# Loading the second block's input-projection weights into the two-slot ring as two half-slot transfers, with matching counts for the split into high and low parts

A Trainium2 kernel in raw Bass, reviewed for correctness before it was run.

## The reference

~~~python
import math
import jax, jax.numpy as jnp
from jax import lax
import numpy as np
D_MODEL = 1024
BATCH = 1
SEQ = 512
DEPTH = 1
CTX_LEN = 256
GRID_W = 64
D_MIX = D_MODEL
D_CONV = D_MIX // 2
D_RWKV = D_MIX - D_CONV
RWKV_HEAD = 64
RWKV_HEADS = D_RWKV // RWKV_HEAD
W_LORA = 64
A_LORA = 64
G_LORA = 128
N_DIR = 2
D_FF = ((8 * D_MODEL // 3 + 127) // 128) * 128
PROJ = 3 * D_CONV + 3 * D_RWKV + W_LORA + A_LORA + G_LORA
RMS_EPS = 1e-6
GN_EPS = 64e-5
DECAY_SCALE = math.exp(-0.5)
def rms_norm(x, g):
    xf = x.astype(jnp.float32)
    y = xf * lax.rsqrt(jnp.mean(xf * xf, axis=-1, keepdims=True) + RMS_EPS)
    return (y * g.astype(jnp.float32)).astype(x.dtype)
def modulate(h, shift, scale):
    return h * (1 + scale) + shift
def split_proj(p):
    sizes = (D_CONV, D_CONV, D_CONV, D_RWKV, D_RWKV, D_RWKV, W_LORA, A_LORA, G_LORA)
    idx = [int(i) for i in np.cumsum(sizes)[:-1]]
    return jnp.split(p, idx, axis=-1)
def shortconv1d(u, w):
    up = jnp.pad(u, ((0, 0), (1, 1), (0, 0)))
    return up[:, :-2] * w[0] + up[:, 1:-1] * w[1] + up[:, 2:] * w[2]
def dwconv_grid(u, w, b, rows, cols):
    bsz, t, ch = u.shape
    img = u.reshape(bsz, rows, cols, ch)
    out = lax.conv_general_dilated(img, w[:, :, None, :].astype(u.dtype), (1, 1), "SAME",
                                   dimension_numbers=("NHWC", "HWIO", "NHWC"),
                                   feature_group_count=ch)
    return out.reshape(bsz, t, ch) + b
def to_heads(t):
    return t.astype(jnp.float32).reshape(t.shape[0], t.shape[1], RWKV_HEADS, RWKV_HEAD)
def wkv_scan(state0, r, decay, kk, b, v, k, reverse):
    def step(S, inp):
        r_t, w_t, kk_t, b_t, v_t, k_t = inp
        sa = jnp.einsum("bhvk,bhk->bhv", S, kk_t)
        S = (S * w_t[:, :, None, :] - sa[..., None] * b_t[:, :, None, :]
             + v_t[..., None] * k_t[:, :, None, :])
        return S, jnp.einsum("bhvk,bhk->bhv", S, r_t)
    xs = tuple(jnp.swapaxes(t, 0, 1) for t in (r, decay, kk, b, v, k))
    S, ys = lax.scan(step, state0, xs, reverse=reverse)
    return S, jnp.swapaxes(ys, 0, 1)
def rwkv_scans(r, k, v, w_lo, a_lo, lp, init):
    kk = to_heads(k * lp["k_k"])
    kk = kk * lax.rsqrt(jnp.maximum(jnp.sum(kk * kk, axis=-1, keepdims=True), 1e-24))
    rh, vh = to_heads(r), to_heads(v)
    y_sum = None
    finals = []
    for d in range(N_DIR):
        decay = jnp.exp(-DECAY_SCALE * jax.nn.sigmoid(lp["w0"][d] + jnp.tanh(w_lo) @ lp["w_up"][d]))
        a = jax.nn.sigmoid(lp["a0"][d] + a_lo @ lp["a_up"][d])
        k_d = k * (1 + (a - 1) * lp["k_a"])
        state, y = wkv_scan(init[d], rh, to_heads(decay), kk, kk * to_heads(a), vh, to_heads(k_d),
                            reverse=(d == 1))
        y_sum = y if y_sum is None else y_sum + y
        finals.append(state)
    return y_sum, finals
def rwkv_output(y, r, k, v, g_lo, lp):
    bsz, t = y.shape[:2]
    mu = jnp.mean(y, axis=-1, keepdims=True)
    var = jnp.mean(jnp.square(y - mu), axis=-1, keepdims=True)
    yn = ((y - mu) * lax.rsqrt(var + GN_EPS)).reshape(bsz, t, D_RWKV) * lp["ln_g"] + lp["ln_b"]
    bonus = jnp.sum(to_heads(r) * to_heads(k) * lp["r_k"].astype(jnp.float32), axis=-1, keepdims=True) * to_heads(v)
    gate = jax.nn.sigmoid(g_lo) @ lp["g_up"]
    return ((yn + bonus.reshape(bsz, t, D_RWKV)) * gate).astype(r.dtype)
def mixer_block(h, lp, init, need_output):
    cb, cc, cx, r, k, v, w_lo, a_lo, g_lo = split_proj(h @ lp["w_in"])
    y, finals = rwkv_scans(r, k, v, w_lo, a_lo, lp, init)
    if not need_output:
        return None, finals
    y_conv = cb * shortconv1d(cc * cx, lp["conv_a_w"])
    y_rwkv = rwkv_output(y, r, k, v, g_lo, lp)
    return jnp.concatenate([y_conv, y_rwkv], axis=-1) @ lp["w_out"], finals
def conv_ffn(h, lp, rows, cols):
    gate, val = jnp.split(h @ lp["ffn_w_up"], 2, axis=-1)
    gate = dwconv_grid(gate, lp["ffn_conv_w"], lp["ffn_conv_b"], rows, cols)
    return (jax.nn.silu(gate) * val) @ lp["ffn_w_down"]
def first_inputs(seed: int = 0) -> dict:
    key = jax.random.key(seed)
    ks = jax.random.split(key, 32)
    L, D = DEPTH, D_MODEL
    def nrm(k, shape, s):
        return jax.random.normal(k, shape, jnp.float32) * s
    return {
        "x": nrm(ks[0], (BATCH, SEQ, D), 1.0),
        "c": nrm(ks[1], (BATCH, D), 1.0),
        "ctx": nrm(ks[2], (BATCH, CTX_LEN, D), 1.0),
        "c_ctx": nrm(ks[3], (D,), 1.0),
        "ada_w": nrm(ks[4], (L, D, 6 * D), 0.5 * D ** -0.5),
        "ada_b": nrm(ks[5], (L, 6 * D), 0.01),
        "norm1_g": 1.0 + nrm(ks[6], (L, D), 0.1),
        "norm2_g": 1.0 + nrm(ks[7], (L, D), 0.1),
        "w_in": nrm(ks[8], (L, D, PROJ), D ** -0.5),
        "conv_a_w": nrm(ks[9], (L, 3, D_CONV), 3 ** -0.5),
        "rw_w0": nrm(ks[10], (L, N_DIR, D_RWKV), 0.5),
        "rw_w_up": nrm(ks[11], (L, N_DIR, W_LORA, D_RWKV), 0.5 * W_LORA ** -0.5),
        "rw_a0": nrm(ks[12], (L, N_DIR, D_RWKV), 0.5),
        "rw_a_up": nrm(ks[13], (L, N_DIR, A_LORA, D_RWKV), 0.5 * A_LORA ** -0.5),
        "rw_k_k": 0.85 + nrm(ks[14], (L, D_RWKV), 0.05),
        "rw_k_a": 1.0 + nrm(ks[15], (L, D_RWKV), 0.05),
        "rw_r_k": nrm(ks[16], (L, RWKV_HEADS, RWKV_HEAD), 0.1),
        "rw_g_up": nrm(ks[17], (L, G_LORA, D_RWKV), G_LORA ** -0.5),
        "rw_ln_g": 1.0 + nrm(ks[18], (L, D_RWKV), 0.1),
        "rw_ln_b": nrm(ks[19], (L, D_RWKV), 0.01),
        "w_out": nrm(ks[20], (L, D_MIX, D), D_MIX ** -0.5),
        "ffn_w_up": nrm(ks[21], (L, D, 2 * D_FF), D ** -0.5),
        "ffn_conv_w": nrm(ks[22], (L, 3, 3, D_FF), 1.0 / 3.0),
        "ffn_conv_b": nrm(ks[23], (L, D_FF), 0.01),
        "ffn_w_down": nrm(ks[24], (L, D_FF, D), D_FF ** -0.5),
        "final_g": 1.0 + nrm(ks[25], (D,), 0.1),
    }
def first_block(x, c, ctx, c_ctx, ada_w, ada_b, norm1_g, norm2_g, w_in, conv_a_w,
              rw_w0, rw_w_up, rw_a0, rw_a_up, rw_k_k, rw_k_a, rw_r_k, rw_g_up, rw_ln_g, rw_ln_b,
              w_out, ffn_w_up, ffn_conv_w, ffn_conv_b, ffn_w_down, final_g):
    bsz = x.shape[0]
    rows = x.shape[1] // GRID_W
    zero_state = jnp.zeros((bsz, RWKV_HEADS, RWKV_HEAD, RWKV_HEAD), jnp.float32)
    for l in range(DEPTH):
        last = l == DEPTH - 1
        lp = {
            "w_in": w_in[l], "conv_a_w": conv_a_w[l], "w0": rw_w0[l], "w_up": rw_w_up[l],
            "a0": rw_a0[l], "a_up": rw_a_up[l], "k_k": rw_k_k[l], "k_a": rw_k_a[l],
            "r_k": rw_r_k[l], "g_up": rw_g_up[l], "ln_g": rw_ln_g[l], "ln_b": rw_ln_b[l],
            "w_out": w_out[l], "ffn_w_up": ffn_w_up[l], "ffn_conv_w": ffn_conv_w[l],
            "ffn_conv_b": ffn_conv_b[l], "ffn_w_down": ffn_w_down[l],
        }
        mod = jax.nn.silu(c) @ ada_w[l] + ada_b[l]
        sh1, sc1, g1, sh2, sc2, g2 = [m[:, None, :] for m in jnp.split(mod, 6, axis=-1)]
        csh1, csc1, cg1, csh2, csc2, cg2 = jnp.split(jax.nn.silu(c_ctx) @ ada_w[l] + ada_b[l], 6, axis=-1)
        hc = modulate(rms_norm(ctx, norm1_g[l]), csh1, csc1)
        out_c, ctx_states = mixer_block(hc, lp, (zero_state, zero_state), not last)
        hx = modulate(rms_norm(x, norm1_g[l]), sh1, sc1)
        out_x, _ = mixer_block(hx, lp, ctx_states, True)
        x = x + g1 * out_x
        hx = modulate(rms_norm(x, norm2_g[l]), sh2, sc2)
        x = x + g2 * conv_ffn(hx, lp, rows, GRID_W)
        if not last:
            ctx = ctx + cg1 * out_c
            hc = modulate(rms_norm(ctx, norm2_g[l]), csh2, csc2)
            ctx = ctx + cg2 * conv_ffn(hc, lp, 1, ctx.shape[1])
    return rms_norm(x, final_g)
MIX_WIDTH = D_MODEL
HG_HEADS = 4
HG_DK = 128
HG_DV = 128
HG_KEY_WIDTH = HG_HEADS * HG_DK
HG_VAL_WIDTH = HG_HEADS * HG_DV
HG_CHUNK = 64
ATT_HEADS = 8
ATT_KV_HEADS = 2
ATT_GROUP = ATT_HEADS // ATT_KV_HEADS
ATT_HD = 64
ATT_Q_WIDTH = ATT_HEADS * ATT_HD
ATT_KV_WIDTH = ATT_KV_HEADS * ATT_HD
WINDOW = 128
ATT_BLOCK = 128
HG_COLS = 2 * HG_KEY_WIDTH + 2 * HG_VAL_WIDTH
ATT_COLS = ATT_Q_WIDTH + 2 * ATT_KV_WIDTH
IN_COLS = HG_COLS + ATT_COLS
D_FF_2 = 2816
CONV_W = 3
EPS = 1e-6
def rmsnorm(x, w, eps=EPS):
    xf = x.astype(jnp.float32)
    inv = lax.rsqrt(jnp.mean(xf * xf, axis=-1, keepdims=True) + eps)
    return (xf * inv * w.astype(jnp.float32)).astype(x.dtype)
def hgrn2_chunkwise(q, k, v, log_f):
    B, S, H, DK = q.shape
    DV = v.shape[-1]
    n = S // HG_CHUNK
    def to_chunks(a):
        return a.astype(jnp.float32).reshape(B, n, HG_CHUNK, H, a.shape[-1]).transpose(1, 0, 3, 2, 4)
    qc, kc, vc, gc = to_chunks(q), to_chunks(k), to_chunks(v), to_chunks(log_f)
    causal = jnp.tril(jnp.ones((HG_CHUNK, HG_CHUNK), dtype=bool))[:, :, None]
    def step(state, inp):
        qi, ki, vi, gi = inp
        b = jnp.cumsum(gi, axis=2)
        rel = b[:, :, :, None, :] - b[:, :, None, :, :]
        decay = jnp.exp(jnp.where(causal, rel, -jnp.inf))
        scores = jnp.einsum('bhtk,bhsk,bhtsk->bhts', qi, ki, decay)
        intra = jnp.einsum('bhts,bhsv->bhtv', scores, vi)
        inter = jnp.einsum('bhtk,bhkv->bhtv', qi * jnp.exp(b), state)
        b_last = b[:, :, -1:, :]
        new_state = state * jnp.exp(b_last)[:, :, 0, :, None] + jnp.einsum(
            'bhsk,bhsv->bhkv', ki * jnp.exp(b_last - b), vi)
        return new_state, intra + inter
    state0 = jnp.zeros((B, H, DK, DV), jnp.float32)
    _, out = lax.scan(step, state0, (qc, kc, vc, gc))
    return out.transpose(1, 0, 3, 2, 4).reshape(B, S, H, DV)
def sliding_window_attention_with_sinks(q, k, v, sinks):
    B, S = q.shape[0], q.shape[1]
    nb = S // ATT_BLOCK
    scale = 1.0 / math.sqrt(ATT_HD)
    qb = q.astype(jnp.float32).reshape(B, nb, ATT_BLOCK, ATT_KV_HEADS, ATT_GROUP, ATT_HD)
    def band_keys(a):
        ap = jnp.pad(a.astype(jnp.float32), ((0, 0), (ATT_BLOCK, 0), (0, 0), (0, 0)))
        ap = ap.reshape(B, nb + 1, ATT_BLOCK, ATT_KV_HEADS, ATT_HD)
        return jnp.concatenate([ap[:, :-1], ap[:, 1:]], axis=2)
    kb, vb = band_keys(k), band_keys(v)
    scores = jnp.einsum('bnqhgd,bnkhd->bnhgqk', qb, kb) * scale
    qi = jnp.arange(ATT_BLOCK)[:, None]
    kj = jnp.arange(2 * ATT_BLOCK)[None, :]
    dist = qi + ATT_BLOCK - kj
    band = (dist >= 0) & (dist < WINDOW)
    key_pos = jnp.arange(nb)[:, None] * ATT_BLOCK + jnp.arange(2 * ATT_BLOCK)[None, :] - ATT_BLOCK
    mask = band[None] & (key_pos >= 0)[:, None, :]
    scores = jnp.where(mask[None, :, None, None], scores, -jnp.inf)
    sink = sinks.astype(jnp.float32).reshape(ATT_KV_HEADS, ATT_GROUP)[None, None, :, :, None, None]
    m = jnp.maximum(jnp.max(scores, axis=-1, keepdims=True), sink)
    p = jnp.exp(scores - m)
    denom = jnp.sum(p, axis=-1, keepdims=True) + jnp.exp(sink - m)
    out = jnp.einsum('bnhgqk,bnkhd->bnqhgd', p / denom, vb)
    return out.reshape(B, S, ATT_HEADS * ATT_HD)
def causal_depthwise_conv(a, w, b):
    C = a.shape[-1]
    y = lax.conv_general_dilated(
        a, w[:, None, :].astype(a.dtype), window_strides=(1,), padding=[(CONV_W - 1, 0)],
        dimension_numbers=('NWC', 'WIO', 'NWC'), feature_group_count=C)
    return y + b.astype(a.dtype)
def second_inputs(seed: int = 0) -> dict:
    key = jax.random.key(seed)
    ks = jax.random.split(key, 16)
    f32 = jnp.float32
    nrm = lambda k, shape, s: jax.random.normal(k, shape, f32) * s
    return {
        "x": jax.random.normal(ks[0], (BATCH, SEQ, D_MODEL), f32),
        "norm_mix_w": 1.0 + nrm(ks[1], (DEPTH, D_MODEL), 0.02),
        "w_in": nrm(ks[2], (DEPTH, D_MODEL, IN_COLS), D_MODEL ** -0.5),
        "b_attn": nrm(ks[3], (DEPTH, ATT_COLS), 0.02),
        "lb_logits": nrm(ks[4], (DEPTH + 1, HG_KEY_WIDTH), 0.1),
        "hg_norm_w": 1.0 + nrm(ks[5], (DEPTH, HG_DV), 0.02),
        "sinks": nrm(ks[6], (DEPTH, ATT_HEADS), 0.5),
        "w_out": nrm(ks[7], (DEPTH, MIX_WIDTH, D_MODEL), MIX_WIDTH ** -0.5),
        "norm_ffn_w": 1.0 + nrm(ks[8], (DEPTH, D_MODEL), 0.02),
        "w_gate": nrm(ks[9], (DEPTH, D_MODEL, D_FF_2), D_MODEL ** -0.5),
        "w_up": nrm(ks[10], (DEPTH, D_MODEL, D_FF_2), D_MODEL ** -0.5),
        "conv_w": nrm(ks[11], (DEPTH, CONV_W, D_FF_2), CONV_W ** -0.5),
        "conv_b": nrm(ks[12], (DEPTH, D_FF_2), 0.02),
        "w_down": nrm(ks[13], (DEPTH, D_FF_2, D_MODEL), D_FF_2 ** -0.5),
        "final_norm_w": 1.0 + nrm(ks[14], (D_MODEL,), 0.02),
    }
def second_block(x, norm_mix_w, w_in, b_attn, lb_logits, hg_norm_w, sinks, w_out,
              norm_ffn_w, w_gate, w_up, conv_w, conv_b, w_down, final_norm_w):
    B, S, _ = x.shape
    lb_all = jnp.cumsum(jax.nn.softmax(lb_logits.astype(jnp.float32), axis=0), axis=0)[:DEPTH]
    h = x
    for l in range(DEPTH):
        u = rmsnorm(h, norm_mix_w[l])
        proj = u @ w_in[l]
        hq, hf, hi, hg, att = jnp.split(
            proj, [HG_KEY_WIDTH, 2 * HG_KEY_WIDTH, 2 * HG_KEY_WIDTH + HG_VAL_WIDTH, HG_COLS], axis=-1)
        lb = lb_all[l]
        f = lb + (1.0 - lb) * jax.nn.sigmoid(hf.astype(jnp.float32))
        log_f = jnp.log(f).reshape(B, S, HG_HEADS, HG_DK)
        k_hg = (1.0 - f).reshape(B, S, HG_HEADS, HG_DK)
        q_hg = hq.astype(jnp.float32).reshape(B, S, HG_HEADS, HG_DK) * (HG_DK ** -0.5)
        v_hg = hi.reshape(B, S, HG_HEADS, HG_DV)
        o_hg = hgrn2_chunkwise(q_hg, k_hg, v_hg, log_f)
        o_hg = rmsnorm(o_hg, hg_norm_w[l]).reshape(B, S, HG_VAL_WIDTH)
        o_hg = (o_hg * jax.nn.silu(hg.astype(jnp.float32))).astype(h.dtype)
        att = att + b_attn[l]
        aq, ak, av = jnp.split(att, [ATT_Q_WIDTH, ATT_Q_WIDTH + ATT_KV_WIDTH], axis=-1)
        o_att = sliding_window_attention_with_sinks(
            aq.reshape(B, S, ATT_HEADS, ATT_HD),
            ak.reshape(B, S, ATT_KV_HEADS, ATT_HD),
            av.reshape(B, S, ATT_KV_HEADS, ATT_HD),
            sinks[l]).astype(h.dtype)
        mix = jnp.concatenate([o_hg, o_att], axis=-1)
        h = h + mix @ w_out[l]
        v = rmsnorm(h, norm_ffn_w[l])
        gate = causal_depthwise_conv(v @ w_gate[l], conv_w[l], conv_b[l])
        h = h + (jax.nn.silu(gate) * (v @ w_up[l])) @ w_down[l]
    return rmsnorm(h, final_norm_w)
def setup_inputs(seed=0):
    out = dict(first_inputs(seed))
    for name, value in second_inputs(seed + 1).items():
        if name != "x":
            out[name + "_2"] = value
    return out
def reference(
    x, c, ctx, c_ctx, ada_w, ada_b, norm1_g, norm2_g, w_in, conv_a_w, rw_w0, rw_w_up, rw_a0,
    rw_a_up, rw_k_k, rw_k_a, rw_r_k, rw_g_up, rw_ln_g, rw_ln_b, w_out, ffn_w_up, ffn_conv_w,
    ffn_conv_b, ffn_w_down, final_g, norm_mix_w_2, w_in_2, b_attn_2, lb_logits_2, hg_norm_w_2,
    sinks_2, w_out_2, norm_ffn_w_2, w_gate_2, w_up_2, conv_w_2, conv_b_2, w_down_2,
    final_norm_w_2,
):
    x = first_block(
        x, c, ctx, c_ctx, ada_w, ada_b, norm1_g, norm2_g, w_in, conv_a_w, rw_w0, rw_w_up, rw_a0,
        rw_a_up, rw_k_k, rw_k_a, rw_r_k, rw_g_up, rw_ln_g, rw_ln_b, w_out, ffn_w_up, ffn_conv_w,
        ffn_conv_b, ffn_w_down, final_g,
    )
    return second_block(
        x, norm_mix_w_2, w_in_2, b_attn_2, lb_logits_2, hg_norm_w_2, sinks_2, w_out_2,
        norm_ffn_w_2, w_gate_2, w_up_2, conv_w_2, conv_b_2, w_down_2, final_norm_w_2,
    )
_drawn_inputs = setup_inputs
def setup_inputs(seed=0):
    import zlib
    import numpy as np
    out = dict(_drawn_inputs(seed))
    spreads = {}
    factors = {'ctx': 3.706,
     'c_ctx': 8.0,
     'rw_w_up': 3.573,
     'rw_k_k': 8.0,
     'rw_k_a': 5.677,
     'rw_ln_g': 3.886,
     'rw_ln_b': 8.0,
     'ffn_conv_b': 8.0,
     'b_attn_2': 3.978,
     'hg_norm_w_2': 5.973,
     'sinks_2': 8.0,
     'norm_ffn_w_2': 3.902,
     'conv_b_2': 5.795,
     'final_norm_w_2': 2.865}
    for name, (base, spread) in spreads.items():
        noise = np.random.default_rng([zlib.crc32(name.encode()), seed]).standard_normal(out[name].shape)
        drawn = base * np.exp(spread * noise) if base else spread * noise
        out[name] = __import__('jax').numpy.asarray(drawn.astype(out[name].dtype))
    for name, factor in factors.items():
        out[name] = (out[name] * factor).astype(out[name].dtype)
    return out
~~~

## The kernel before

This version passed the check below.

Parts that the change does not touch are left out, as marked.

~~~python
from contextlib import ExitStack
import numpy as np
import concourse.bass as bass
from concourse import mybir
F32 = mybir.dt.float32
F32R = mybir.dt.float32r
U32 = mybir.dt.uint32
ALU = mybir.AluOpType
ACT = mybir.ActivationFunctionType
AX = mybir.AxisListType
P = 128
D = 1024
KB = D // P
TX = 512
TC = 256
TT = TC + TX
DFF = 2816
FB = DFF // P
HALF = FB // 2
GRID_W = 64
GRID_H = TX // GRID_W
DECAY = float(np.exp(-0.5))
EPS = 1e-6
GN_EPS = 64e-5
HD = 64
L = 64
NJ = 4
NCC, NCX = TC // L, TX // L
NC = NCC + NCX
LEVELS = 6
HC = 128
NH = 4
NB = TX // HC
NQ = 8
HLEV = 7
LOW = 32
NHB = NH * NB
VEC = {}
# ... lines 39 to 45 left out
NVEC = _n
CON = {}
# ... lines 48 to 52 left out
NCON = _n
AT_LEVEL = CON["maskw"][0]
NFIRST = CON["maskw"][0]
NLEVEL = 6 * LOW
def constants():
# ... lines 58 to 75 left out
            m = (t >> l == s >> l) & (t >> (l - 1) & 1 == late)
            per.append(m[:, (np.arange(L) >> (l - 1) & 1) == d])
        maskw.append(np.stack(per, 1))
        partner = (t == (s ^ 1))
        masky1.append(partner[:, (np.arange(L) & 1) == late])
        before, upto = (t < s, t <= s) if d == 0 else (t > s, t >= s)
        masknr.append(np.concatenate([np.where(before, -1.0, 0.0), upto], 1))
        maskkr.append(np.concatenate([before, upto], 1))
    for name, a in (("maskw", maskw), ("masky1", masky1), ("masknr", masknr), ("maskkr", maskkr)):
        put(name, both(np.stack(a, 1)))
    reset = np.ones((NJ, L))
    reset[:, 0] = 0
    put("reset", np.broadcast_to(reset, (P, NJ, L)))
    t, s = np.arange(LOW)[:, None], np.arange(LOW)[None, :]
    level = np.stack([t == s] + [(t >> l == s >> l) & (t >> (l - 1) & 1 == 1) & (s >> (l - 1) & 1 == 0)
                                 for l in range(1, 6)])
    c[:, NCON:] = np.tile(level.transpose(2, 0, 1).reshape(LOW, NLEVEL), (P // LOW, 1))
    return c
def band_masks():
    q, k = np.arange(HC)[:, None], np.arange(2 * HC)[None, :]
    band = (q + HC - k >= 0) & (q + HC - k < HC)
    m = np.stack([band & (k >= HC), band, band, band])
    return np.ascontiguousarray(np.where(m, 0.0, -3e38).transpose(1, 0, 2).astype(np.float32))
RING = 2
STAGES = (("ADA1", 8, 1), ("W_IN", 8, 2), ("W_INB", 1, 3), ("W_INC", 4, 4), ("ADA2", 16, 1), ("W_OUT", 4, 2),
          ("UP1", FB, 2), ("DOWN1", 16, 1), ("W_IN2", 11, 2), ("W_OUT2", 4, 2), ("UP2", FB, 2), ("DOWN2", 16, 1))
SLOT, DONE = {}, []
_n = _g = 0
for _name, _slots, _per in STAGES:
    SLOT[_name] = _g
    for _ in range(_slots):
        _n += _per
        DONE.append(_n)
    _g += _slots
PARTS = 4
PACED = range(SLOT["ADA2"] + 2, SLOT["W_OUT"] + 2)
LANDED, _count = [], [0, 0]
for _g in range(_g):
    if _g >= SLOT["W_IN"]:
        _count[_g % 2] += PARTS if _g in PACED else 1
    LANDED.append(_count[_g % 2])
WHOLE = ("ADA1", "ADA2")
PIECE, FREED = {}, []
_n = 0
for _name, _slots, _per in STAGES:
    PIECE[_name] = _n
    for _ in range(_slots):
        if _name not in WHOLE:
            _n += 1 if _name.startswith("DOWN") else 2
            FREED.append(("w_lo", _n))
        else:
            FREED.append(("product", DONE[len(FREED)]))
def in_pairs(eng, n, body, peel=False):
    first = 0
    if peel:
        body(0, 0)
        body(0, 1)
        first = 1
    with eng.Fori(first, n // 2) as i:
        body(i, 0)
        body(i, 1)
    if n % 2:
        body(n // 2, 0)
def two_blocks(nc, xT, ctxT, vec, con, band, w8, w11, lora, gup, outT):
    with ExitStack() as ctx:
        def sb(name, shape, dt=F32):
            return ctx.enter_context(nc.sbuf_tensor(name, shape, dt))
        s = {}
        def sem(*names):
            for name in names:
                s[name] = ctx.enter_context(nc.semaphore(name))
        banks = [ctx.enter_context(nc.psum_tensor(f"bank{b}", [P, 512], F32)) for b in range(8)]
        x = sb("x", [P, KB, TX])
        v = sb("v", [P, NVEC])
        k_ = sb("k_", [P, NCON])
        ring = sb("ring", [P, RING, 2 * KB * P])
        mod = sb("mod", [P, 6 * KB, 2])
        gains = sb("gains", [P, 3, KB])
# ... lines 154 to 157 left out
        NARENA = 41792
        def overlay(name, at, dt, *shape):
            assert at + int(np.prod(shape)) <= NARENA
            with nc.sbuf_tensor(f"{name}_from", [P, at], F32) if at else ExitStack():
                with nc.sbuf_tensor(name, [P, *shape], dt) as a:
# ... lines 163 to 195 left out
        w_out2 = pieces("w_out2", 36 * TX, 40 * TX)
        w_of = {"W_IN": w_in, "W_INB": w_in, "W_INC": w_in, "W_OUT": w_out, "UP1": w_up, "W_IN2": w_in2,
                "W_OUT2": w_out2, "UP2": w_up}
        arena = sb("arena", [P, NARENA])
        class Area:
# ... lines 201 to 263 left out
        AS, AV = Area(at_scan), Area(4 * TT)
        class Scan:
# ... lines 266 to 270 left out
            def rest(self, d):
                A = AS if d else AV
# ... lines 273 to 281 left out
        for d, sc in enumerate(scans):
            sc.rest(d)
        assert AV.at <= 9 * TT and AS.at <= NARENA - 4 * P
        A3 = Area(staged + 6144)
        yst, yc, ysq, y_free, y_free2, y_free3, y_rwkv = (A3.take(4, TX) for _ in range(7))
# ... lines 287 to 300 left out
        Z = [A5.take(NHB * HC) for _ in range(2)]
# ... lines 302 to 317 left out
        MIXED = (4, 5, 0, 1, 2, 3, 6, 7)
# ... lines 319 to 322 left out
        def keys_of(i):
            return slice(0 if i else HC, 2 * HC)
        sem("x_in", "ctx_in", "vec_in", "con_in", "con_in2", "lora_in", "ada_in0", "ada_in1", "ada_in2", "slot_in0", "slot_in1")
        sem("product", "taken")
        sem("silu_c", "ada_row", "ada_turned", "mod", "squares", "square_sum", "mean_sq", "root", "root_mm", "sq_acc", "normed")
        sem("w_hi", "w_lo", "h_f", "h_hi", "act_hi", "act_lo")
        sem("silu_pad", "head_sq", "head_sum", "head_rec", "head_root", "low_tanh", "conv_ready", "presets", "rkr",
            "z_mm", "gate", "pre_mm", "pre_out")
        sem("y_mean", "y_centred", "y_root_mm", "g_sig", "gate_mm", "mixed")
        per_scan = ("cum", "pe", "einv", "kt", "rt", "bh", "kd", "kh", "nr_mm", "nr", "kr_mm", "kr", "tok_mm", "tok",
                    "gu_mm", "gu", "ds_mm", "S", "y_mm", "y_out", "nx_mm", "w", "dx_mm", "X", "Y1", "Y")
        for d in range(2):
            sem(*(f"{n}{d}" for n in per_scan))
        sem("pads_clean", "gate_in", "first_tap", "conv", "silu", "val_free")
        sem("masks_in", "lb", "forget", "cum_f", "cum_scan", "keys_hg", "g_silu", "pads2")
        sem("h_d", "h_e", "h_z", "h_mm", "h_s", "h_t", "h_ec", "h_qe", "h_v_mm", "h_v", "h_k_mm", "h_k", "h_ds", "h_S",
            "h_o_mm", "h_o", "h_r_mm", "h_n")
        sem("a_s_mm", "a_ds", "a_p", "a_es", "a_pn", "a_v_mm", "a_v", "a_t_mm", "a_t", "a_o_mm", "a_o")
        sem("mix2", "out")
        sem("dve_step", "act_step", "pool_step")
        class Steps:
            def __init__(self, eng, name):
                self.eng, self.sem, self.n, self.per, self.i = eng, s[name], 0, 0, 0
            def do(self, ins):
                ins.then_inc(self.sem, 1)
                self.n += 1
            def last(self, but=0):
                self.eng.wait_ge(self.sem, self.n - but + self.per * self.i)
            def loop(self, i, per):
                self.i, self.per, self.at = i, per, self.n
            def end(self, turns):
                assert self.n - self.at == self.per, (self.n - self.at, self.per)
                self.n = self.at + self.per * turns
                self.per = self.i = 0
        def slot_view(g, blocks=2 * KB):
            return ring[:, g % 2, 0:blocks * P].rearrange("p (k m) -> p k m", m=P)
        def slot_ready(eng, g, i):
            eng.wait_ge(s[f"slot_in{g % 2}"], 16 * LANDED[g] + 16 * i)
        def place(d, n):
            if n < NCC:
                return n * L if d == 0 else TC - L - n * L
            return TC + (n - NCC) * L if d == 0 else TT - L - (n - NCC) * L
        def side(a, l, e):
            return a.rearrange("p (b e s) -> p b e s", e=2, s=1 << l - 1)[:, :, e, :]
        def sides(a, l, e):
            return a.rearrange("p j (b e s) -> p (j b) e s", e=2, s=1 << l - 1)[:, :, e, :]
        HALVES = (slice(0, HD), slice(HD, P))
        bank = [banks[0:4], banks[4:8]]
        def four(b, at, w, of=None):
            return b[:, at:at + NJ * (of or w)].rearrange("p (j t) -> p j t", j=NJ)[:, :, 0:w]
        st = rstd_c[:, 0:8]
        sums_a = [banks[4 + b][:, 0:1] for b in range(4)]
        sums_b = [banks[2][:, 0:1], banks[3][:, 0:1], banks[0][:, 0:1], banks[2][:, 1:2]]
        rr = rstd[:, :]
        FIRST = SLOT["W_IN"]
        TAKEN_IN = 35
        block = ctx.enter_context(nc.Block())
        @block.sync
        def _(sp):
            def load(g, i, src, at, used):
                if used is not None:
                    sp.wait_ge(s[used[0]], used[1])
                if src is w8:
                    to = ring[:, g % 2, :].rearrange("p (c n) -> p c n", c=2)
                    ap = w8[bass.ds(2 * at + 4 * i, 2)].rearrange("c p n -> p c n")
                else:
                    to = ring[:, g % 2, 0:HALF * P]
                    ap = w11[bass.ds(at + 2 * i, 1)].rearrange("c p n -> p (c n)")
                sp.dma_start(to, ap).then_inc(s[f"slot_in{g % 2}"], 16)
            def load_stage(name, src, at, begun=0):
                g = SLOT[name]
                _, n, per = next(st for st in STAGES if st[0] == name)
                for u in range(begun, min(2, n)):
                    load(g + u, 0, src, at + u, FREED[g + u - 2] if g > FIRST else None)
                if n > 3:
                    with sp.Fori(1, n // 2) as i:
                        for u in range(2):
                            by, n0 = FREED[g + u]
                            step = FREED[g + u + 2][1] - n0
                            load(g + u, i, src, at + u, (by, n0 - step + step * i))
                if n > 2 and n % 2:
                    load(g, n // 2, src, at, FREED[g + n - 3])
            def load_paced(g, at, m, u):
                sp.wait_ge(s["product"], DONE[g - 2])
                to = ring[:, g % 2, :].rearrange("p (c n) -> p c n", c=2)
                for e in range(PARTS):
                    l = 3 + 2 * u + e // 2
                    sp.wait_ge(s[("nx_mm0", "dx_mm0")[e % 2]], 5 * m + l - 1)
                    c, half = e // 2, slice(KB * P // 2 * (e % 2), KB * P // 2 * (e % 2 + 1))
                    sp.dma_start(to[:, c, half], w8[2 * at + c][:, half]).then_inc(s[f"slot_in{g % 2}"], 16)
            sp.dma_start(v[:, :], vec).then_inc(s["vec_in"], 16)
            def load_ada(first, n, name):
                at = staged + 6144 + 2 * KB * P * first if first < 7 else 0
                sp.dma_start(arena[:, at:at + 2 * KB * P * n].rearrange("p (c n) -> p c n", c=2 * n),
                             w8[2 * first:2 * (first + n)].rearrange("c p n -> p c n")).then_inc(s[name], 16)
            sp.dma_start(k_[:, 0:NFIRST], con[:, 0:NFIRST]).then_inc(s["con_in"], 16)
            sp.dma_start(ctx_sb, ctxT).then_inc(s["ctx_in"], 16)
            sp.dma_start(x[:, :, :], xT).then_inc(s["x_in"], 16)
            load_ada(0, 3, "ada_in0")
            load_ada(3, 3, "ada_in1")
            load(FIRST, 0, w8, 8, None)
            load_ada(6, 1, "ada_in2")
            load_ada(7, 1, "ada_in2")
            load_stage("W_IN", w8, 8, 1)
            sp.dma_start(k_[:, NFIRST:NCON], con[:, NFIRST:NCON]).then_inc(s["con_in2"], 16)
            sp.wait_ge(s["product"], DONE[SLOT["W_IN"] - 1])
            sp.dma_start(up.rearrange("p a b c d -> p (a b c d)"), lora).then_inc(s["lora_in"], 16)
            sp.dma_start(gup_sb, gup).then_inc(s["lora_in"], 16)
            load_stage("W_INB", w8, 16)
            load_stage("W_INC", w8, 17)
            g = SLOT["ADA2"]
            for u in range(2):
                load(g + u, 0, w8, 21 + u, FREED[g + u - 2])
            for m in range(8):
                for u in range(2):
                    g = PACED[2 * m + u]
                    load_paced(g, 21 + g - SLOT["ADA2"], m, u)
            load_stage("W_OUT", w8, 37, 2)
            load_stage("UP1", w8, 41)
            load_stage("DOWN1", w11, 0)
            for n, slot in enumerate((2, 3, 0, 1, 4, 5, 10, 8, 9, 6, 7)):
                g = SLOT["W_IN2"] + n
                load(g, 0, w8, 63 + slot, FREED[g - 2])
                if n == 3:
                    sp.dma_start(band_sb, band[:, 1, :]).then_inc(s["masks_in"], 16)
                    sp.dma_start(k_[:, AT_LEVEL:AT_LEVEL + NLEVEL], con[:, NCON:]).then_inc(s["masks_in"], 16)
            load_stage("W_OUT2", w8, 74)
            load_stage("UP2", w8, 78)
            load_stage("DOWN2", w11, 16)
            for k in range(0, KB, 2):
                sp.wait_ge(s["normed"], 8 * KB + k + 2)
                sp.dma_start(outT[:, k:k + 2], x[:, k:k + 2, :]).then_inc(s["out"], 16)
            sp.wait_ge(s["out"], 16 * KB // 2)
        @block.tensor
        def _(pe):
            mm = nc.tensor.matmul
            def ada_rows(w, out):
                for k in range(2):
                    for q in range(4):
                        last = mm(out[32 * q:32 * q + 32, :].rearrange("r (c m) -> r c m", c=2), siluc[:, 2 * q + k, :],
                                  w[:, :, 2 * q + k, :], start=k == 0, stop=k == 1, tile_position=(0, 32 * q))
                last.then_inc(s["product"], 1)
            def ada_sums(g):
                pe.wait_ge(s["ada_row"], g + 1)
                for m in range(2 * g, 2 * g + 2):
                    last = mm(banks[3][:, 2 * m:2 * m + 2], ada_row[:, m // 4, P * (m % 4):P * (m % 4) + P], quarters,
                              start=True, stop=True)
                return last
            norms = [0]
            def sum_squares(sq, bank, t):
                for k in range(KB):
                    pe.wait_ge(s["squares"], norms[0] * KB + k + 1)
                    last = mm(bank[:, 0:t], ones, sq[:, k, :], start=k == 0, stop=k == KB - 1)
                last.then_inc(s["square_sum"], 1)
                norms[0] += 1
            def blocks_summed(sums, src, first, last):
                for b, to in enumerate(sums):
                    ins = mm(to, src[:, P * b:P * b + P], ones[:, 0:1], start=first, stop=last)
                return ins
            def sum_rest(acc, count):
                pe.wait_ge(s["sq_acc"], count)
                blocks_summed(sums_a, acc, True, False)
            def sum_last(sq, count):
                pe.wait_ge(s["squares"], count)
                blocks_summed(sums_a, sq, False, True).then_inc(s["square_sum"], 1)
            def root_spread(bank, at):
                for b in range(4):
# ... lines 490 to 494 left out
            def split_product(out, w, n, hi, lo, k0, first, last, when=None):
                for k in range(n):
                    if when is not None:
                        pe.wait_ge(s[when[0]], when[1] + k + 1)
                    for m, (a, b) in enumerate(((0, lo), (1, hi), (0, hi))):
                        ins = mm(out, w[:, a, k, :], of_block(b, k0 + k),
                                 start=first and k == 0 and m == 0, stop=last and k == n - 1 and m == 2)
                ins.then_inc(s["product"], 1)
            def paired_product(outs, ws, hi, lo, normed):
                for k in range(KB):
                    pe.wait_ge(s["normed"], normed + k + 1)
                    for out, w in zip(outs, ws):
                        for m, (a, b) in enumerate(((0, lo), (1, hi), (0, hi))):
                            ins = mm(out, w[:, a, k, :], of_block(b, k), start=k == 0 and m == 0,
                                     stop=k == KB - 1 and m == 2)
                        if k == KB - 1:
                            ins.then_inc(s["product"], 1)
            def stage(name, prods, taken, normed=None, before_last=None, base=0, begun=False):
                n0 = PIECE[name]
                n = next(st[1] for st in STAGES if st[0] == name)
                q = len(prods)
                def body(i, u):
                    start = isinstance(i, int) and i == 0
                    if start and u == 0 and begun:
                        return
                    if start and u == 0 and normed is not None:
                        pe.wait_ge(s["w_lo"], n0 + 2)
                        if taken > 1:
# ... lines 523 to 526 left out
                    for c, (blk, (hi, lo), t) in enumerate(prods):
                        pe.wait_ge(s["w_lo"], 4 * i + n0 + 2 * u + blk + 1)
                        if not start:
                            pe.wait_ge(s["taken"], 2 * q * i + taken + q * u + c + 1 - 2 * q)
                        if before_last and (i, u, c) == (1, 1, 3):
                            pe.wait_ge(s["head_rec"], 1)
                        split_product(banks[(base + q * u + c) % (2 * q)][:, 0:t], w_of[name][blk], KB, hi, lo, 0, True, True)
# ... lines 534 to 551 left out
            def ffn_up(name, used, normed, beside=()):
                n0 = PIECE[name]
                def body(i, u):
                    if isinstance(i, int) and i == 0 and u == 0 and not beside:
                        pe.wait_ge(s["w_lo"], n0 + 2)
                        paired_product([banks[c][:, :] for c in range(2)], w_up, hf_hi, hf_lo, normed)
                        return
                    for c in range(2):
                        pe.wait_ge(s["w_lo"], 4 * i + n0 + 2 * u + c + 1)
                        if not (isinstance(i, int) and i == 0):
                            pe.wait_ge(s[("gate_in", "val_free")[c]], 2 * i + used + u - 1)
                        first = isinstance(i, int) and i == 0 and u == 0 and c == 0
                        split_product(banks[2 * u + c][:, :], w_up[c], KB, hf_hi, hf_lo, 0, True, True,
                                      ("normed", normed) if first else None)
                        if isinstance(i, int) and i == 0 and u == 0 and beside:
                            beside[c]()
                in_pairs(pe, FB, body, peel=True)
            def ffn_down(name, taken, used):
                n0 = PIECE[name]
                def tile(i, m):
                    start = isinstance(i, int) and m == 0
                    if start:
                        pe.wait_ge(s["gate_in"], used + FB - 1)
                    else:
                        pe.wait_ge(s["taken"], taken + 2 * i + m - 1)
                    for half in range(2):
                        pe.wait_ge(s["w_lo"], 4 * i + n0 + 2 * m + half + 1)
                        split_product(banks[m][:, :], w_down[half], HALF, act_hi, act_lo, HALF * half,
                                      half == 0, half == 1, ("act_lo", used + HALF * half) if start else None)
                tile(0, 0)
                tile(0, 1)
# ... lines 583 to 601 left out
            stage("W_INC", [(0, hx, TX), (0, hc_, TC), (1, hx, TX), (1, hc_, TC)], 19, before_last=head_sums)
            def done(name, d, count):
                if count > 0:
                    pe.wait_ge(s[f"{name}{d}"], count)
            def tiles(out, lhs, rhs):
                for j in range(NJ):
# ... lines 608 to 892 left out
            def same_token():
# ... lines 894 to 896 left out
                for b in range(NHB):
                    for p in range(0, P, LOW):
                        at = slice(HC * b + p, HC * b + p + LOW)
                        last = mm(banks[2][p:p + LOW, LOW * b:LOW * b + LOW], k[:, at], q[:, at], start=True, stop=True,
                                  tile_position=(0, p))
                last.then_inc(s["h_mm"], 1)
            def level_low(l):
# ... lines 904 to 907 left out
                for b in range(NHB):
                    for p in range(0, P, LOW):
                        at = slice(HC * b + p, HC * b + p + LOW)
                        last = mm(banks[2 + l % 2][p:p + LOW, LOW * b:LOW * b + LOW], z[:, at], z[:, at], start=True,
                                  stop=True, tile_position=(0, p))
# ... lines 913 to 956 left out
            def state_term2(n):
                if n == 2:
                    pe.wait_ge(s["h_S"], 1)
                for hd in range(NH):
                    at = slice(HC * n, HC * n + HC)
                    last = mm(banks[2 + n % 2][:, HC * hd:HC * hd + HC], k_tok2[:, hd, at], v_tok2[:, hd, at],
                              start=True, stop=True)
                last.then_inc(s["h_ds"], 1)
            def outputs(hd):
# ... lines 966 to 970 left out
                for n in range(NB):
                    at = slice(HC * n, HC * n + HC)
                    last = mm(banks[2 + hd % 2][:, at], v_tok2[:, hd, at], sT[:, hd, at], start=True, stop=n == 0)
                    if n > 0:
                        last = mm(banks[2 + hd % 2][:, at], S_in[n][:, hd, :], qe[:, hd, at], start=False, stop=True)
                last.then_inc(s["h_o_mm"], 1)
            def output_sums():
# ... lines 978 to 1033 left out
            def out2_begun(first, last):
                for n in range(first, last):
# ... lines 1036 to 1039 left out
                    for c in range(2):
                        for m, (a, b) in enumerate(((0, mx_lo), (1, mx_hi), (0, mx_hi))):
                            ins = mm(banks[2 + c][:, :], w_out2[c][:, a, k, :], of_block(b, k),
                                     start=n == 0 and m == 0, stop=n == KB - 1 and m == 2)
                        if n == KB - 1:
                            ins.then_inc(s["product"], 1)
# ... lines 1046 to 1103 left out
            attended(6)
            pe.wait_ge(s["w_lo"], PIECE["W_OUT2"] + 2)
            out2_begun(0, 6)
            weights_turned(7)
            attended(7)
            out2_begun(6, KB)
            pe.wait_ge(s["a_o"], 8)
            stage("W_OUT2", [(c, (mx_hi, mx_lo), TX) for c in range(2)], 73, base=2, begun=True)
            def sums_up2():
                sum_rest(acc_out, 4)
                sum_last(sq_out2[:, KB - 1, :], 6 * KB)
            def root_up2():
                pe.wait_ge(s["root"], 5)
                root_spread(banks[4], 0)
            pe.wait_ge(s["taken"], 80)
            ffn_up("UP2", FB, 7 * KB, (sums_up2, root_up2))
            ffn_down("DOWN2", 81, FB)
            sum_rest(acc_down[0], 5)
            sum_last(hf[:, KB - 1, :], 7 * KB)
            pe.wait_ge(s["root"], 6)
            root_spread(banks[4], 0)
        @block.scalar
        def _(se):
            act_f = nc.scalar.activation
            steps = Steps(se, "act_step")
            se.wait_ge(s["vec_in"], 16)
            se.wait_ge(s["silu_pad"], 1)
            act_f(siluc[:, :, 0:2], vcol("cs", KB, 2), ACT.Silu).then_inc(s["silu_c"], 1)
            def squares(src, to, after=None):
                for k in range(KB):
                    if after:
                        se.wait_ge(s[after[0]], after[1] + k + 1)
                    act_f(to[:, k, :], src[:, k, :], ACT.Square).then_inc(s["squares"], 1)
            roots = [0]
            def root(r):
                roots[0] += 1
                se.wait_ge(s["mean_sq"], roots[0])
                act_f(r, r, ACT.Sqrt).then_inc(s["root"], 1)
            def high(w, g, blocks, at, used, i, step):
                slot_ready(se, g, i)
                se.wait_ge(s["product"], used + step * i)
                act_f(w[:, 0], slot_view(g)[:, at:at + blocks, :], ACT.Copy).then_inc(s["w_hi"], 1)
            def split_up(name, i, u, c):
                p0 = DONE[SLOT[name] - 1]
                used = p0 if isinstance(i, int) and i == 0 and u == 0 else p0 + 2 * u - 2 + c + 1
                high(w_of[name][c], SLOT[name] + u, KB, c * KB, used, i, 4)
            def split_down(name, i, m, half):
                p0 = DONE[SLOT[name] - 1]
                start = isinstance(i, int) and i == 0 and m == 0
                g = SLOT[name] + 2 * m + half
                slot_ready(se, g, 2 * i)
                if not (start and half == 0):
                    se.wait_ge(s["product"], p0 if start else p0 + 2 * m + half - 1 + 4 * i)
                act_f(w_down[half][:, 0], slot_view(g, HALF), ACT.Copy).then_inc(s["w_hi"], 1)
            def split_first(name):
                for c in range(2):
                    split_up(name, 0, 0, c)
            split_n = [0]
            def squares_split(name, taken, to, gain=None, then=None):
                for j in range(4):
                    for c in range(2):
                        m = 2 * j + c
                        if j < 3:
                            split_up(name, (j + 1) // 2, (j + 1) % 2, c)
                        elif then:
                            high(w_up[c], SLOT[then], KB, c * KB, DONE[SLOT[name] - 1], 0, 0)
                        se.wait_ge(s["taken"], taken + m + 1)
                        if gain is not None:
                            act_f(hf_hi[:, m, :], x[:, m, :], ACT.Copy, scale=gain[:, m:m + 1]).then_inc(s["h_hi"], 1)
                        act_f(to[:, m, :], x[:, m, :], ACT.Square).then_inc(s["squares"], 1)
            split_n = [0]
            def split_input(to, src, ready, count):
                for k, (a, b) in enumerate(zip(to, src)):
                    se.wait_ge(s[ready], count + k + 1)
                    act_f(a, b, ACT.Copy).then_inc(s["h_hi"], 1)
            def split_normed(shift, to=hf_hi, src=hf):
# ... lines 1180 to 1200 left out
            def take(to, bank, product, **kw):
                se.wait_ge(s["product"], product)
                act_f(to, bank, ACT.Copy, **kw).then_inc(s["taken"], 1)
            p_in = DONE[SLOT["W_IN"] - 1]
            def next_high(name, i, u, c, used, step):
                g = SLOT[name] + u + 1
                high(w_of[name][c], g, KB, c * KB, used, i, step)
            def take_x(i, u):
# ... lines 1209 to 1224 left out
            def take_xc(i, u):
                for c in range(4):
                    m = 1 + 4 * i + 2 * u + c // 2
                    to = kv[:, bass.ds(m, 1), TC:TT] if c % 2 == 0 else kv[:, bass.ds(m, 1), 0:TC]
                    if c % 2 == 0 and not (isinstance(i, int) and i == 1 and u == 1):
                        next_high("W_INC", i, u, c // 2, p_in + 19 + 4 * u + c + 2, 8)
                    take(to, banks[4 * u + c][:, 0:TX if c % 2 == 0 else TC], p_in + 20 + 8 * i + 4 * u + c)
# ... lines 1232 to 1258 left out
            act_f(g_lo, g_lo, ACT.Sigmoid).then_inc(s["g_sig"], 1)
            def done(name, d, count):
                if count > 0:
                    se.wait_ge(s[f"{name}{d}"], count)
            def update_in(n, d, k):
                done("gu_mm", d, 2 * n + k + 1)
# ... lines 1265 to 1291 left out
            for n in range(-2, NC):
# ... lines 1293 to 1299 left out
                if -1 <= n < 7:
                    se.wait_ge(s["product"], DONE[SLOT["ADA2"] + 2 * (n + 1) + 1])
                    act_f(ada_row2.rearrange("p u t -> p (u t)"), banks[0][:, 0:2 * P], ACT.Copy).then_inc(s["ada_row"], 1)
                if 0 <= m < NC - 1:
# ... lines 1304 to 1327 left out
            def ffn(first, up, down, taken, name):
                p0 = DONE[SLOT[up] - 1]
                def act_high(j):
                    se.wait_ge(s["val_free"], first + j + 1)
                    return act_hi[:, bass.ds(j, 1), :].rearrange("p a t -> p (a t)")
                def first_tap(i, u):
                    se.wait_ge(s["first_tap"], 4 * i + 2 * u + 1)
                    se.wait_ge(s["gate_in"], 2 * i + u + 1)
                    if not (isinstance(i, int) and i == 0):
                        se.wait_ge(s["silu"], 2 * i + u - 1)
                    act_f(conv[u].rearrange("p (y x) -> p y x", y=GRID_H), pad[u][:, 0:GRID_H, 0:GRID_W], ACT.Identity,
                          scale=tap_w[u][:, 0:1], bias=tap_w[u][:, 9:10]).then_inc(s["first_tap"], 1)
                def body(i, u, last=False):
                    start = isinstance(i, int) and i == 0
                    if last:
                        split_down(down, 0, 0, 0)
                    if not (start and first == 0):
                        se.wait_ge(s["conv"], first + 2 * i + u - 1)
                    if name == 1:
# ... lines 1347 to 1354 left out
                    if name == 1:
                        first_tap(i, u)
                    if not (start and u == 0):
                        j = 2 * i + u - 1
                        act_f(act_high(j), silu[1 - u], ACT.Copy).then_inc(s["act_hi"], 1)
# ... lines 1360 to 1374 left out
                body(FB // 2 - 1, 1, last=True)
                def tile(i, m, last=False):
                    if not last:
                        split_down(down, i + m, 1 - m, 0)
# ... lines 1379 to 1449 left out
            def attended_out(u):
                i, jj = u % NB, u // NB
                se.wait_ge(s["a_o_mm"], u + 1)
                act_f(aq[:, 2 * jj:2 * jj + 2, HC * i:HC * i + HC],
                      banks[u % 2][:, 0:2 * HC].rearrange("p (a t) -> p a t", a=2), ACT.Copy).then_inc(s["a_o"], 1)
            def mixed_high(k, src, ready, count):
                se.wait_ge(s[ready], count)
                act_f(mx_hi[:, k, :], src, ACT.Copy).then_inc(s["h_hi"], 1)
            for t in range(4):
# ... lines 1459 to 1558 left out
        def _(pool):
            nc.gpsimd.memset(siluc[:, :, :], 0.0).then_inc(s["silu_pad"], 1)
            pool.wait_ge(s["con_in"], 16)
            pool.wait_ge(s["con_in2"], 16)
            pool.wait_ge(s["product"], DONE[SLOT["ADA2"] - 1])
            for d, sc in enumerate(scans):
                nc.gpsimd.memset(sc.S, 0.0).then_inc(s["presets"], 1)
                nc.gpsimd.memset(sc.w6, 0.0).then_inc(s["presets"], 1)
                nc.gpsimd.memset(sc.pe[:, :, (L if d else 0):(L if d else 0) + 1], 1.0).then_inc(s["presets"], 1)
                nc.gpsimd.tensor_tensor(sc.Y1, ident[:, 0:L].unsqueeze(1).broadcast_to([P, NJ, L]),
                                        ident[:, L:P].unsqueeze(1).broadcast_to([P, NJ, L]),
                                        ALU.add).then_inc(s["presets"], 1)
            def done(name, d, count):
                if count > 0:
                    pool.wait_ge(s[f"{name}{d}"], count)
            steps = Steps(pool, "pool_step")
            def times(to, a, b, name, d):
# ... lines 1576 to 1638 left out
        def _(dve):
            V = nc.vector
# ... lines 1641 to 1700 left out
            def low_up(name, i, u, c):
                dve.wait_ge(s["w_hi"], 4 * i + PIECE[name] + 2 * u + c + 1)
                w = w_of[name][c]
                V.tensor_tensor(w[:, 1], slot_view(SLOT[name] + u)[:, c * KB:c * KB + KB, :], w[:, 0],
                                ALU.subtract).then_inc(s["w_lo"], 1)
            def low_down(name, i, m, half):
                dve.wait_ge(s["w_hi"], 4 * i + PIECE[name] + 2 * m + half + 1)
                w = w_down[half]
                V.tensor_tensor(w[:, 1], slot_view(SLOT[name] + half, HALF), w[:, 0],
# ... lines 1710 to 1727 left out
            def low_pieces(name, n):
                def slot(i, u):
                    for c in range(2):
                        low_up(name, i, u, c)
# ... lines 1732 to 1787 left out
            for j in range(NJ):
                dve.wait_ge(s["pre_mm"], NJ + NC // 2 + j + 1)
                V.tensor_tensor(bonus[:, j, :], banks[6 + j % 2][:, :], vT[:, j, TC:TT],
                                ALU.mult).then_inc(s["pre_out"], 1)
            def done(name, d, count):
                if count > 0:
                    dve.wait_ge(s[f"{name}{d}"], count)
            def flat(a):
                return a.rearrange("p a b -> p (a b)")
# ... lines 1797 to 2000 left out
            def ffn(first, up, down, taps, per, gate=None, scale=None):
                p0 = DONE[SLOT[up] - 1]
                def body(i, u, last=False):
                    if not last:
                        low_up(up, i + u, 1 - u, 0)
# ... lines 2006 to 2034 left out
                p1 = DONE[SLOT[down] - 1]
                def tile(i, m, last=False):
                    if not last:
                        low_down(down, i + m, 1 - m, 0)
# ... lines 2039 to 2338 left out
def kernel(**inputs):
# ... lines 2340 to 2343 left out
    args = {n: nc.dram_tensor(n, a.shape, mybir.dt.from_np(a.dtype), kind="ExternalInput").ap()
            for n, a in arrays.items()}
    out = nc.dram_tensor("outT", (P, KB, TX), F32, kind="ExternalOutput").ap()
# ... lines 2347 to 2351 left out
~~~

## The change

The weight ring has two slots, and each `W_IN2` slot holds two blocks of 8 x 128 columns. The change loads each block with its own DMA. The first block's half is refilled as soon as its low part has been made, and the Scalar engine can begin the high part of block 0 when that half has landed instead of waiting for the whole slot. `LANDED` counts two transfers per slot in this stage, and `slot_ready` takes a `first` flag that asks for one transfer less.

~~~diff
--- before.py
+++ after.py
@@ -108,12 +108,13 @@
         DONE.append(_n)
     _g += _slots
 PARTS = 4
 PACED = range(SLOT["ADA2"] + 2, SLOT["W_OUT"] + 2)
+HALVED = range(SLOT["W_IN2"], SLOT["W_OUT2"])
 LANDED, _count = [], [0, 0]
 for _g in range(_g):
     if _g >= SLOT["W_IN"]:
-        _count[_g % 2] += PARTS if _g in PACED else 1
+        _count[_g % 2] += PARTS if _g in PACED else 2 if _g in HALVED else 1
     LANDED.append(_count[_g % 2])
 WHOLE = ("ADA1", "ADA2")
 PIECE, FREED = {}, []
 _n = 0
@@ -355,10 +356,10 @@
                 self.n = self.at + self.per * turns
                 self.per = self.i = 0
         def slot_view(g, blocks=2 * KB):
             return ring[:, g % 2, 0:blocks * P].rearrange("p (k m) -> p k m", m=P)
-        def slot_ready(eng, g, i):
-            eng.wait_ge(s[f"slot_in{g % 2}"], 16 * LANDED[g] + 16 * i)
+        def slot_ready(eng, g, i, first=False):
+            eng.wait_ge(s[f"slot_in{g % 2}"], 16 * (LANDED[g] - (1 if first else 0)) + 16 * i)
         def place(d, n):
             if n < NCC:
                 return n * L if d == 0 else TC - L - n * L
             return TC + (n - NCC) * L if d == 0 else TT - L - (n - NCC) * L
@@ -441,9 +442,13 @@
             load_stage("UP1", w8, 41)
             load_stage("DOWN1", w11, 0)
             for n, slot in enumerate((2, 3, 0, 1, 4, 5, 10, 8, 9, 6, 7)):
                 g = SLOT["W_IN2"] + n
-                load(g, 0, w8, 63 + slot, FREED[g - 2])
+                for c in range(2):
+                    by, count = FREED[g - 2]
+                    sp.wait_ge(s[by], count if n < 2 else count - 1 + c)
+                    half = slice(KB * P * c, KB * P * (c + 1))
+                    sp.dma_start(ring[:, g % 2, half], w8[2 * (63 + slot) + c]).then_inc(s[f"slot_in{g % 2}"], 16)
                 if n == 3:
                     sp.dma_start(band_sb, band[:, 1, :]).then_inc(s["masks_in"], 16)
                     sp.dma_start(k_[:, AT_LEVEL:AT_LEVEL + NLEVEL], con[:, NCON:]).then_inc(s["masks_in"], 16)
             load_stage("W_OUT2", w8, 74)
@@ -1139,9 +1144,9 @@
                 roots[0] += 1
                 se.wait_ge(s["mean_sq"], roots[0])
                 act_f(r, r, ACT.Sqrt).then_inc(s["root"], 1)
             def high(w, g, blocks, at, used, i, step):
-                slot_ready(se, g, i)
+                slot_ready(se, g, i, g in HALVED and at == 0)
                 se.wait_ge(s["product"], used + step * i)
                 act_f(w[:, 0], slot_view(g)[:, at:at + blocks, :], ACT.Copy).then_inc(s["w_hi"], 1)
             def split_up(name, i, u, c):
                 p0 = DONE[SLOT[name] - 1]
~~~

## The check

The check is the build for the chip, then a run in the instruction-level simulator with its race detector on. The run must end, and the outputs must be finite and agree with the reference within bounds. The ways it can end:

A. it passes
B. a data race: two accesses to the same memory (SBUF, PSUM or DRAM) that nothing orders, a PSUM bank conflict among them
C. a semaphore race: a wait that different increments can meet, or an increment or clear that is not ordered with a wait and can change what the wait sees
D. deadlock or hang: instructions wait on each other for ever, whether the build finds the cycle, the simulator stops, or the run times out
E. NaN or inf turns up in an output or on the way
F. wrong values: finite, but they differ from the reference by more than the check allows
G. a read of memory that was never written or still holds another tile's data, or an access out of bounds
H. the build refuses the kernel: no space, an operand or instruction that the hardware rules do not allow, or a check of the builder such as low-precision accumulation
I. the chip stops the program with an error

## The review, before the run

**Slot numbers.** The stages place `W_IN2` at slots 79 to 89 and `W_OUT2` at 90. `PACED` is 23 to 38, and `HALVED` covers exactly the 11 `W_IN2` slots. On `slot_in1`, `LANDED[77]` is 35 - 8 + 32 = 59, so `LANDED[79]` is now 61. On `slot_in0`, `LANDED[78]` is 60 and `LANDED[80]` is 62. Later stages inherit the larger base and still add 16 per pair, which matches their single loads.

**Refill of a half (write after read).** `PIECE["W_IN2"]` is 94, so `FREED[79]` is `("w_lo", 96)`. For n = 2 the halves wait for 95 and 96. `low_up` makes block 0, then block 1, and each follows its `w_hi`, so both readers of a half are finished before it is overwritten. For n < 2 both halves wait for the full count (93, 94), which is right because a DOWN1 slot spans 1408 columns and crosses the 1024 boundary. Safe.

**Shapes and source.** `ring[:, g % 2, half]` is [128, 1024], and `w8[2 * (63 + slot) + c]` is one [128, 1024] chunk, as `load_paced` already uses it. The source rows match the old `load`. Safe.

**Deadlock.** The new SP waits are equal to or weaker than the old ones, and their order is unchanged. No cycle is visible.

**Landing of a half (read after write).** This place deserves the least trust. Both halves increment one semaphore: `.then_inc(s[f"slot_in{g % 2}"], 16)`. For block 0 the reader now waits for an intermediate value, `16 * (LANDED[g] - (1 if first else 0))`.

Take g = 79. `slot_in1` stands at 944, and the two DMAs are issued back to back because their waits are identical. The Scalar engine's wait for block 0 is 960. Nothing orders the two transfers. The Trainium skill's page "DMA: Bandwidth & Descriptors" says that one DMA's increment arrives in parts from up to 16 engines, and that two DMAs in flight on one semaphore can fill each other's count. Ten increments from half 0 and six from half 1 make 960 with half 0 incomplete. Half 1 finishing first makes 960 as well. `act_f(w[:, 0], slot_view(g)...)` could then copy columns that are still being written.

For n >= 2 the second half waits for one more `w_lo`, but that says nothing about whether the first transfer has landed, so the overlap remains possible.

The visible older code avoids this pattern. `load_paced` puts four parts on one semaphore, but `LANDED` counts all four. Consecutive single loads of one parity are separated by `FREED`. Separate streams have separate names (`con_in`, `con_in2`, `ada_in0`, `ada_in1`).

**The pair index.** `slot_ready` still adds `16 * i`, yet a pair of `W_IN2` slots now adds 32 per parity. If the omitted code reaches slot 81 through `split_up("W_IN2", 1, 0, c)`, block 0 waits for 16 x 60 + 16 = 976. That was already reached when slot 79 landed; the right number is 992. Block 1 waits for 992 instead of 1008. That would be a plain read against the DMA's write. If those calls pass the true g with i = 0, the numbers are right. The calls are not shown, and in either case slot 79 meets the shared-semaphore problem first.

**DVE side.** `low_up` relies on `w_hi` alone, so it inherits whatever ordering the Scalar engine's wait gives.

**PSUM and numerics.** No bank use, dtype or arithmetic changes.

Chances: A 0.12, B 0.20, C 0.59, D 0.02, E 0.01, F 0.04, G 0.01, H 0.01, I 0.00.

Forecast: C

## The result

The version failed with a semaphore race.

~~~text
SemaphoreRace: Activation (I-10704) waits for semaphore $110 slot_in1 >= 960, which can be met by SP (I-334) (incremented it to 960) and also by SP (I-336) (incremented it to 976): on hardware the wait may pass after either.
~~~

## Why

The fault is that two transfers share one semaphore while the reader waits for the value halfway between them.

On the writer's side, the new loop starts two DMAs per slot, and both end in `.then_inc(s[f"slot_in{g % 2}"], 16)`. On the reader's side, `slot_ready(se, g, i, g in HALVED and at == 0)` waits for `16 * (LANDED[g] - (1 if first else 0)) + 16 * i`.

The message's numbers fit trip n = 0 of the SP loop, which is slot 79. On `slot_in1`, `LANDED[77]` is 59, so the semaphore stands at 944. SP waits for `FREED[77]`, so slot 77 has been read before either half starts. `LANDED[79]` is 61, and with i = 0 block 0 waits for 16 x 60 = 960. The two halves raise the semaphore to 960 and then 976, the two increments the tool lists. For n < 2 both halves wait for the same `count`, so the second can be in flight with the first. Nothing makes its increment wait until the Scalar engine has passed 960. That value therefore does not say which half has landed.

Before the change the same 960 was sound. It was the count of the single DMA for slot 79, and the next increment of that parity waited for `w_lo` 96, after both blocks had been read.

Later slots have the same defect. The second half then waits for one more `w_lo` of the old slot, which says nothing about the new first half or its reader.

The early refill opens a second ambiguity, not reported in the run. SP may refill half 0 for slot 81 at `w_lo` 95. Block 1 of slot 79 may still be waiting for 976 at that point. The refill's 16 could complete that count in place of slot 79's second half. With block 0 back on the full count this second ambiguity would go too, since `w_lo` 95 would then follow the landing of both halves, but the early start would be lost.

No repair is shown. One that keeps the early start, not run, is a separate semaphore per parity for the first half:

- Add `sem("half_in0", "half_in1")`.
- In the new loop, c = 0 increments `half_in{g % 2}` and c = 1 increments `slot_in{g % 2}`.
- `LANDED` goes back to one per `W_IN2` slot.
- In `high`, for `g in HALVED and at == 0`, wait on `half_in{g % 2}` for `16 * ((g - SLOT["W_IN2"]) // 2 + 1) + 16 * i`. Otherwise wait as before the change.

By the code, this would be a cure and would not merely silence the check. The next increment of each semaphore waits for the `w_lo` that follows the reader of that same half, so only one transfer can meet each wait. Each semaphore also rises by 16 per slot again, so the `16 * i` step fits.

The half-slot shapes, the source rows and the memory order that the refill waits on `w_lo` give have nothing to do with the report.

The evidence does not settle whether other faults follow. The calls that split `W_IN2` are left out, so it stays open whether any passes a nonzero i, for which `16 * i` would be too small when a pair adds 32.

## On a chip

It could do harm: the Trainium skill's page "DMA: Bandwidth & Descriptors" says that two DMAs in flight on one semaphore can fill each other's count, and reports stale data read on trn2 in such a case. Here the Scalar engine could copy old ring contents into the high part of block 0, which can make the products wrong without an error. This rests on that page and the code; no chip run is shown.

## The review in hindsight

The review named the cause and the right letter. The deciding step was to put numbers on the first slot: `slot_in1` at 944, the wait at 960, two DMAs issued on identical waits, and then "Nothing orders the two transfers." The tool's 960 is that wait, and its 976 is the semaphore after both halves, 16 x `LANDED[79]`.

One real gap remains. Under "Refill of a half (write after read)" the review checked only the memory and concluded "Safe". The memory order is indeed sound, but the same line, `count if n < 2 else count - 1 + c`, also lets the next increment of the shared semaphore come before block 1's wait is met. For slot 79, a refill allowed at `w_lo` 95 can add 16 while block 1 still waits for 976. So block 1's full-count wait is ambiguous as well, as long as block 0 may pass before both halves have landed.

The suspicion about `16 * i` was rightly left conditional, since the calls are not visible and the run does not decide it.

## What to carry to other kernels

When one transfer is split in two so that a reader can start earlier, check whether the reader waits for an intermediate value of a semaphore that both parts increment. Where both parts can be in flight together, such a value does not say which part landed; give each part that is waited for on its own its own semaphore. When a refill is allowed earlier, recheck every wait still pending on the semaphore that the refill increments, as well as the memory it overwrites.
